# A change to a kernel

A Trainium2 kernel in Tile. Each change is traced through the code before it is run; then its result is given, and at the end why.

## The inputs

From the reference program:

~~~python
D_MODEL = 1024
BATCH = 1
SEQ = 256
DEPTH = 2
CHUNK = 64
Q_BLOCK = 128
ATTN_HEADS = 4
ATTN_WIDTH = D_MODEL // 2
ATTN_HEAD_DIM = ATTN_WIDTH // (2 * ATTN_HEADS)
POOL_WINDOWS = (2, 4, 8, 16)
POOL_GROUPS = len(POOL_WINDOWS)
POOL_WIDTH = D_MODEL // 4
POOL_GROUP_DIM = POOL_WIDTH // POOL_GROUPS
LRU_WIDTH = D_MODEL // 4
LRU_BLOCKS = 4
LRU_BLOCK_DIM = LRU_WIDTH // LRU_BLOCKS
LRU_C = 8.0
CONV_WIDTH = 4
MIX_WIDTH = ATTN_WIDTH + POOL_WIDTH + LRU_WIDTH
IN_WIDTH = 3 * ATTN_WIDTH + POOL_WIDTH + 2 * LRU_WIDTH
IN_SPLITS = (ATTN_WIDTH, 2 * ATTN_WIDTH, 3 * ATTN_WIDTH,
             3 * ATTN_WIDTH + POOL_WIDTH, 3 * ATTN_WIDTH + POOL_WIDTH + LRU_WIDTH)
D_FF = ((8 * D_MODEL // 3 + 127) // 128) * 128
N_EXPERTS = 8
TOP_K = 2
MOE_BLOCK = 256
LN_EPS = 1e-5
HEAD_NORM_EPS = 1e-5
kernel_name = 'hybrid_diffattn_pool_rglru_moe_deepnorm'
~~~

The reference program's inputs, by name, type and shape:

~~~text
x: float32 [1, 256, 1024]
w_in: float32 [2, 1024, 2304]
w_out: float32 [2, 1024, 1024]
attn_lambda: float32 [2, 4, 64]
attn_subln_g: float32 [2, 128]
pool_w: float32 [2, 4, 64, 64]
pool_scale: float32 [2, 256]
conv_w: float32 [2, 4, 256]
conv_b: float32 [2, 256]
lru_wa: float32 [2, 4, 64, 64]
lru_ba: float32 [2, 256]
lru_wi: float32 [2, 4, 64, 64]
lru_bi: float32 [2, 256]
lru_lambda: float32 [2, 256]
ln1_g: float32 [2, 1024]
ln1_b: float32 [2, 1024]
ln2_g: float32 [2, 1024]
ln2_b: float32 [2, 1024]
ffn_w_gate: float32 [1, 1024, 2816]
ffn_w_up: float32 [1, 1024, 2816]
ffn_w_down: float32 [1, 2816, 1024]
router_w: float32 [1, 1024, 8]
moe_w_gate: float32 [1, 8, 1024, 2816]
moe_w_up: float32 [1, 8, 1024, 2816]
moe_w_down: float32 [1, 8, 2816, 1024]
~~~

## The kernel

This version passes the check below.

~~~python
import math
from contextlib import ExitStack
import concourse.bass as bass
from concourse import mybir
from concourse._compat import with_exitstack
from concourse.masks import make_identity
F32 = mybir.dt.float32
F32R = mybir.dt.float32r
I32 = mybir.dt.int32
AF = mybir.ActivationFunctionType
ALU = mybir.AluOpType
AX = mybir.AxisListType
PSUM = bass.MemoryType.PSUM
P = 128
T = 256
NT = T // P
D = 1024
KD = D // P
DEPTH = 2
HEADS = 4
HD = 64
ATT = 512
LRU_C = 8.0
DFF = 2816
NE = 8
LN_EPS = 1e-5
HEAD_EPS = 1e-5
ALPHA = (2.0 * DEPTH) ** 0.25
NEG = -1.0e30
FC = 512
RAW_BUFS = 8
MORE_BUFS = 4
SPLIT_BUFS = 5
def bcast_rows(ap, offset, n):
    return bass.AP(tensor=ap.tensor, offset=ap.offset + offset, ap=[[0, P], [1, n]])
@with_exitstack
def trunk(ctx, tc, x, w_in, w_out, col_params, row_params, block_params,
          ln1_g, ln1_b, ln2_g, ln2_b, ffn_w_gate, ffn_w_up, ffn_w_down,
          router_w, moe_w_gate, moe_w_up, moe_w_down, out):
    nc = tc.nc
    vec, act, gp, pe = nc.vector, nc.scalar, nc.gpsimd, nc.tensor
    const = ctx.enter_context(tc.tile_pool(name="const", bufs=1))
    rawp = ctx.enter_context(tc.tile_pool(name="rawp", bufs=RAW_BUFS))
    hip = ctx.enter_context(tc.tile_pool(name="hip", bufs=SPLIT_BUFS))
    lop = ctx.enter_context(tc.tile_pool(name="lop", bufs=SPLIT_BUFS))
    dense = ctx.enter_context(ExitStack())
    mid = dense.enter_context(tc.tile_pool(name="mid", bufs=1))
    accp = dense.enter_context(tc.tile_pool(name="accp", bufs=4, space=PSUM))
    mmp = dense.enter_context(tc.tile_pool(name="mmp", bufs=3, space=PSUM))
    tpp = dense.enter_context(tc.tile_pool(name="tpp", bufs=1, space=PSUM))
    rings = [rawp] * RAW_BUFS
    taken = [0]
    def raw_tile(shape):
        pool = rings[taken[0] % len(rings)]
        taken[0] += 1
        raw = pool.tile(shape, F32, tag="raw", name="raw")
        return raw
    def weight(src, halves=False):
        _, na, nb = src.shape
        raw = raw_tile([P, na, nb])
        for s in (slice(0, na // 2), slice(na // 2, na)) if halves else (slice(0, na),):
            nc.sync.dma_start(raw[:, s, :], src[:, s, :])
        parts = []
        for a0 in range(0, na, na // 2):
            s = slice(a0, a0 + na // 2)
            hi = hip.tile([P, na // 2, nb], F32R, tag="hi", name="hi")
            act.copy(hi, raw[:, s, :])
            lo = lop.tile([P, na // 2, nb], F32R, tag="lo", name="lo")
            vec.tensor_sub(lo, raw[:, s, :], hi.bitcast(F32))
            parts += [(hi[:, i, :], lo[:, i, :]) for i in range(na // 2)]
        return parts
    def part(w, s):
        return w[0][:, s], w[1][:, s]
    def cols(w, c0, n):
        return w[:, c0:c0 + n].rearrange("(k p) n -> p k n", p=P)
    def rows(w, k0, n):
        return w[k0 * P:(k0 + n) * P, :].rearrange("(k p) n -> p k n", p=P)
    def split_to(hi, lo, src):
        act.copy(hi, src)
        vec.tensor_sub(lo, src, hi.bitcast(F32))
    def mm3(ps, lhs, rhs, first, last):
        (lh, ll), (rh, rl) = lhs, rhs
        pe.matmul(ps, lh, rh, start=first, stop=False)
        pe.matmul(ps, ll, rh, start=False, stop=False)
        pe.matmul(ps, lh, rl, start=False, stop=last)
    x_nat = const.tile([P, NT, D], F32, tag="x_nat", name="x_nat")
    ident = const.tile([P, P], F32, tag="ident", name="ident")
    make_identity(nc, ident)
    NPAR = 36
    base = {nm: 16 + 4 * i for i, nm in enumerate(("conv_b", "ba", "bi", "lam", "psc"))}
    par = mid.tile([P, NPAR], F32, tag="par", name="par")
    negl = mid.tile([P, DEPTH], F32, tag="negl", name="negl")
    clam = mid.tile([P, 4], F32, tag="clam", name="clam")
    gsub = mid.tile([P, DEPTH, P], F32, tag="gsub", name="gsub")
    rt_raw = const.tile([P, KD, NE], F32, tag="rt_raw", name="rt_raw")
    cnt = mid.tile([P, 2, T], F32, tag="cnt", name="cnt")
    bd = mid.tile([P, 3, DEPTH, 2, P], F32, tag="bd", name="bd")
    def pcol(nm, l, h):
        c = base[nm] + 2 * l + h
        return par[:, c:c + 1]
    def conv_col(l, j, h):
        c = (l * 4 + j) * 2 + h
        return par[:, c:c + 1]
    expo = const.tile([P, 8], F32, tag="expo", name="expo")
    gp.memset(expo, -0.5)
    def rsqrt(dst, src, scale, eps, n):
        gp.tensor_scalar(dst, src, float(scale), float(eps), op0=ALU.mult, op1=ALU.add)
        gp.tensor_tensor(dst, dst, expo[:, :n], op=ALU.pow)
    def layer_norm(ln, xs, dst, g_t, b_t, t):
        st = ln.tile([P, 2, 6], F32, tag="st", name="st", bufs=2)
        for n in range(2):
            vec.bn_stats(st[:, n, :], xs[:, n * 512:(n + 1) * 512])
        mv = ln.tile([P, 2], F32, tag="mv", name="mv", bufs=2)
        vec.bn_aggr(mv, st.rearrange("p a b -> p (a b)"))
        rs = ln.tile([P, 1], F32, tag="rs", name="rs", bufs=2)
        rsqrt(rs, mv[:, 1:2], 1.0, LN_EPS, 1)
        for n in range(2):
            s = slice(n * 512, (n + 1) * 512)
            vec.scalar_tensor_tensor(dst[:, s], xs[:, s], mv[:, 0:1], g_t[:, s], op0=ALU.subtract, op1=ALU.mult)
            vec.scalar_tensor_tensor(dst[:, s], dst[:, s], rs, b_t[:, s], op0=ALU.mult, op1=ALU.add)
    def transposed_split(tpp, src, hi, lo, t):
        for h in range(2):
            tp = tpp.tile([P, 4, P], F32, tag="tp", name="tp")
            for k in range(4):
                pe.transpose(tp[:, k, :], src[:, (4 * h + k) * P:(4 * h + k + 1) * P], ident)
            s = (slice(None), slice(4 * h, 4 * h + 4), slice(t * P, (t + 1) * P))
            split_to(hi[s], lo[s], tp)
    def gb(g, b, l):
        g_b = raw_tile([P, 2, D])
        nc.sync.dma_start(g_b[:, 0, :], bcast_rows(g, l * D, D))
        nc.sync.dma_start(g_b[:, 1, :], bcast_rows(b, l * D, D))
        return g_b[:, 0, :], g_b[:, 1, :]
    def new_xT():
        return (mid.tile([P, KD, T], F32R, tag="xh", name="xh"), mid.tile([P, KD, T], F32R, tag="xl", name="xl"))
    def project(src, c0):
        w = weight(cols(src, c0, 256))
        ps = mmp.tile([P, 2, T], F32, tag="mm", name="mm")
        for c in range(2):
            s = slice(c * P, (c + 1) * P)
            for k in range(KD):
                mm3(ps[:, c, :], part(w[k], s), (xT[0][:, k, :], xT[1][:, k, :]), k == 0, k == KD - 1)
        return ps
    def project_rows(ps, w, t):
        tok = slice(t * P, (t + 1) * P)
        for k in range(KD):
            mm3(ps, (xT[0][:, k, tok], xT[1][:, k, tok]), w[k], k == 0, k == KD - 1)
    def tmp(i, shape, name):
        tile = mid.tile(shape, F32, tag="t%d" % i, name=name)
        return tile
    few = mid.tile([P, 16], F32, tag="few", name="few")
    gp.iota(few, pattern=[[1, 16]], base=1, channel_multiplier=0, allow_small_or_imprecise_dtypes=True)
    vec.reciprocal(few, few)
    for g, w in enumerate((2, 4, 8, 16)):
        s = slice((g % 2) * 64, (g % 2) * 64 + 64)
        gp.memset(cnt[s, g // 2, :], 1.0 / w)
        gp.tensor_copy(cnt[s, g // 2, 0:w], few[s, 0:w])
    par_rows = mid.tile([NPAR, P], F32, tag="t2", name="par_rows")
    lv = mid.tile([P, DEPTH, 2, 2, HD], F32, tag="pT", name="lv")
    gp.memset(bd, 0.0)
    gp.dma_start(par_rows, col_params)
    def load_params():
        for j in range(2):
            s = slice(j * 64, (j + 1) * 64)
            nc.sync.dma_start(bd[s, :, :, :, s].rearrange("c n l h d -> c (n l h) d"),
                              block_params.rearrange("n l (h j) c d -> j c (n l h) d", j=2)[j])
        n = DEPTH * 4 * HD
        nc.sync.dma_start(lv.rearrange("p l a b d -> p (l a b d)"), bcast_rows(row_params, 0, n))
        nc.sync.dma_start(gsub.rearrange("p l d -> p (l d)"), bcast_rows(row_params, n, DEPTH * P))
        nc.sync.dma_start(rt_raw, router_w.rearrange("o (k p) e -> p (o k) e", p=P))
    def params():
        tp = tpp.tile([P, 4, P], F32, tag="tp", name="tp")
        pe.transpose(tp[:, 0, 0:NPAR], par_rows, ident[0:NPAR, 0:NPAR])
        vec.tensor_copy(par, tp[:, 0, 0:NPAR])
        lamc = par[:, base["lam"]:base["lam"] + 4]
        sp = {k: mid.tile([P, 4], F32, tag="sp" + k, name="sp" + k) for k in "atsqp"}
        act.activation(sp["a"], lamc, AF.Abs)
        act.activation(sp["t"], sp["a"], AF.Exp, scale=-1.0)
        vec.tensor_scalar_add(sp["s"], sp["t"], 2.0)
        vec.reciprocal(sp["s"], sp["s"])
        vec.tensor_mul(sp["s"], sp["s"], sp["t"])
        vec.tensor_mul(sp["q"], sp["s"], sp["s"])
        vec.tensor_scalar_mul(sp["p"], sp["q"], 1.0 / 17)
        for n in (15, 13, 11, 9, 7, 5, 3):
            vec.scalar_tensor_tensor(sp["p"], sp["p"], 1.0 / n, sp["q"], op0=ALU.add, op1=ALU.mult)
        vec.scalar_tensor_tensor(sp["p"], sp["p"], 1.0, sp["s"], op0=ALU.add, op1=ALU.mult)
        vec.tensor_scalar(sp["t"], lamc, -1.0, 0.0, op0=ALU.mult, op1=ALU.max)
        vec.scalar_tensor_tensor(sp["p"], sp["p"], 2.0, sp["t"], op0=ALU.mult, op1=ALU.add)
        vec.tensor_scalar_mul(clam, sp["p"], -LRU_C)
    def row_forms():
        lvp = mid.tile([P, DEPTH, 2, HD], F32, tag="lvp", name="lvp")
        vec.tensor_mul(lvp, lv[:, :, :, 0, :], lv[:, :, :, 1, :])
        lvs = mid.tile([P, DEPTH, 2], F32, tag="lvs", name="lvs")
        vec.reduce_sum(lvs, lvp, axis=AX.X)
        lve = mid.tile([P, DEPTH, 2], F32, tag="lve", name="lve")
        act.activation(lve, lvs, AF.Exp)
        for l in range(DEPTH):
            lam_init = 0.8 - 0.6 * math.exp(-0.3 * l)
            vec.scalar_tensor_tensor(negl[:, l:l + 1], lve[:, l, 1:2], -lam_init, lve[:, l, 0:1],
                                     op0=ALU.add, op1=ALU.subtract)
            vec.tensor_scalar_mul(gsub[:, l, :], gsub[:, l, :], 1.0 - lam_init)
    def acc_banks():
        return [[accp.tile([P, 512], F32, tag="acc", name="acc") for n in range(2)] for t in range(NT)]
    def rows_times(pa, t, lhs, w, first, last):
        tok = slice(t * P, (t + 1) * P)
        for n in range(2):
            s = slice(n * 512, (n + 1) * 512)
            for k in range(2):
                mm3(pa[t][n], (lhs[0][:, k, tok], lhs[1][:, k, tok]), part(w[k], s), first and k == 0, last and k == 1)
    def residual_norm(pa, g_t, b_t, xs, t):
        for n in range(2):
            s = slice(n * 512, (n + 1) * 512)
            vec.scalar_tensor_tensor(xs[:, t, s], x_nat[:, t, s], ALPHA, pa[t][n], op0=ALU.mult, op1=ALU.add)
        layer_norm(const, xs[:, t, :], x_nat[:, t, :], g_t, b_t, t)
    def mixer(l, mixT, then):
        v = mid.tile([P, NT, ATT], F32, tag="v", name="v")
        if l == 0:
            nc.sync.dma_start(x_nat[:, 0, :], x[0:P, :])
        w = [weight(cols(w_in[l], 2 * ATT, 256), l == 0)]
        if l == 0:
            nc.sync.dma_start(x_nat[:, 1, :], x[P:2 * P, :])
            for t in range(NT):
                transposed_split(tpp, x_nat[:, t, :], xT[0], xT[1], t)
        w += [weight(cols(w_in[l], 2 * ATT + 256, 256))]
        for t in range(NT):
            ps = mmp.tile([P, 2, 256], F32, tag="mm", name="mm")
            for c in range(2):
                project_rows(ps[:, c, :], w[c], t)
            act.copy(v[:, t, :], ps.rearrange("p a b -> p (a b)"))
            if l == 0 and t == 0:
                params()
        ps = project(w_in[l], 1792)
        xr = tmp(0, [P, 2, 3 + T], "xr")
        gp.memset(xr[:, :, 0:3], 0.0)
        act.copy(xr[:, :, 3:], ps)
        qT = mid.tile([P, HEADS, T], F32, tag="qT", name="qT")
        kT = mid.tile([P, HEADS, T], F32, tag="kT", name="kT")
        def qk(dst, c0, c):
            act.copy(dst[:, 2 * c:2 * c + 2, :], project(w_in[l], c0 + 256 * c))
        qk(qT, 0, 0)
        if l == 0:
            load_params()
        qk(kT, ATT, 0)
        if l == 0:
            row_forms()
        xc = tmp(1, [P, 2, T], "xc")
        for h in range(2):
            vec.tensor_scalar(xc[:, h, :], xr[:, h, 0:T], conv_col(l, 0, h), pcol("conv_b", l, h),
                              op0=ALU.mult, op1=ALU.add)
            for j in range(1, 4):
                vec.scalar_tensor_tensor(xc[:, h, :], xr[:, h, j:j + T], conv_col(l, j, h), xc[:, h, :],
                                         op0=ALU.mult, op1=ALU.add)
        gates = {}
        for n, nm, b in ((1, "wa", "ba"), (2, "wi", "bi")):
            pg = mmp.tile([P, 2, T], F32, tag="mm", name="mm")
            for h in range(2):
                pe.matmul(pg[:, h, :], bd[:, n, l, h, :], xc[:, h, :], start=True, stop=True)
            gt = tmp(n + 1, [P, 2, T], "gate_" + nm)
            for h in range(2):
                act.activation(gt[:, h, :], pg[:, h, :], AF.Sigmoid, bias=pcol(b, l, h))
            gates[nm] = gt
        av = tmp(4, [P, 2, T], "av")
        th = tmp(0, [P, 2, T], "th")
        for h in range(2):
            c_ = clam[:, 2 * l + h:2 * l + h + 1]
            act.activation(av[:, h, :], gates["wa"][:, h, :], AF.Exp, scale=c_)
            act.activation(th[:, h, :], gates["wa"][:, h, :], AF.Tanh, scale=c_)
        a2 = tmp(5, [P, 2, T], "a2")
        vec.tensor_mul(a2, av, av)
        vec.scalar_tensor_tensor(a2, a2, 1.0, th, op0=ALU.add, op1=ALU.mult)
        act.activation(a2, a2, AF.Sqrt, scale=-1.0)
        vec.tensor_mul(gates["wi"], gates["wi"], xc)
        vec.tensor_mul(a2, a2, gates["wi"])
        hs = tmp(2, [P, 2, T], "hs")
        for h in range(2):
            vec.tensor_tensor_scan(hs[:, h, :], av[:, h, :], a2[:, h, :], 0.0, op0=ALU.mult, op1=ALU.add)
        ps = project(w_in[l], 2048)
        xg = tmp(0, [P, 2, T], "xg")
        act.copy(xg, ps)
        gl = tmp(1, [P, 2, T], "gl")
        vec.tensor_mul(gl, xg, xg)
        vec.tensor_scalar(gl, gl, 0.044715, 1.0, op0=ALU.mult, op1=ALU.add)
        vec.tensor_mul(gl, gl, xg)
        act.activation(gl, gl, AF.Tanh, scale=math.sqrt(2.0 / math.pi))
        vec.scalar_tensor_tensor(gl, gl, 1.0, xg, op0=ALU.add, op1=ALU.mult)
        vec.scalar_tensor_tensor(gl, gl, 0.5, hs, op0=ALU.mult, op1=ALU.mult)
        split_to(mixT[0][:, 6:8, :], mixT[1][:, 6:8, :], gl)
        qk(qT, 0, 1)
        qk(kT, ATT, 1)
        probs = []
        for b in range(NT):
            ke = (b + 1) * P
            hpb = 512 // ke
            tok = slice(b * P, (b + 1) * P)
            sc = []
            for h0 in range(0, HEADS, hpb):
                for m in range(2):
                    pt = mmp.tile([P, hpb, ke], F32, tag="mm", name="sc")
                    r = slice(m * HD, (m + 1) * HD)
                    for j in range(hpb):
                        pe.matmul(pt[:, j, :], qT[r, h0 + j, tok], kT[r, h0 + j, 0:ke], start=True, stop=True)
                    sc.append((h0, m, pt))
            nm = mid.tile([P, 2, HEADS], F32, tag="nm", name="nm")
            rs = mid.tile([P, 2, HEADS], F32, tag="rs%d" % b, name="rs_")
            pr = mid.tile([P, 2, HEADS, ke], F32, tag="pr%d" % b, name="pr")
            for h0, m, pt in sc:
                hs_ = slice(h0, h0 + hpb)
                vec.memset(pt[0:64, :, ke - 64:ke], NEG)
                vec.tensor_reduce(nm[:, m, hs_], pt, axis=AX.X, op=ALU.max)
                vec.tensor_scalar_mul(nm[:, m, hs_], nm[:, m, hs_], -(HD ** -0.5))
                for j in range(hpb):
                    act.activation(pr[:, m, h0 + j, :], pt[:, j, :], AF.Exp, bias=nm[:, m, h0 + j:h0 + j + 1],
                                   scale=HD ** -0.5, accum_out=rs[:, m, h0 + j:h0 + j + 1])
            ratio = mid.tile([P, HEADS], F32, tag="ratio", name="ratio")
            vec.reciprocal(ratio, rs[:, 1, :])
            vec.scalar_tensor_tensor(ratio, ratio, negl[:, l:l + 1], rs[:, 0, :], op0=ALU.mult, op1=ALU.mult)
            vec.reciprocal(rs[:, 0, :], rs[:, 0, :])
            for h in range(HEADS):
                vec.scalar_tensor_tensor(pr[:, 0, h, :], pr[:, 1, h, :], ratio[:, h:h + 1], pr[:, 0, h, :],
                                         op0=ALU.mult, op1=ALU.add)
            probs.append((pr, rs))
        ps = project(w_in[l], 1536)
        PAD = 16
        L = PAD + T
        up = tmp(6, [P, 2, L], "up")
        gp.memset(up[:, :, 0:PAD], 0.0)
        act.copy(up[:, :, PAD:], ps)
        s2 = tmp(0, [P, 2, L], "s2")
        s4 = tmp(1, [P, 2, L], "s4")
        s8 = tmp(3, [P, L], "s8")
        s16 = tmp(4, [P, L], "s16")
        vec.tensor_add(s2[:, :, 1:L], up[:, :, 1:L], up[:, :, 0:L - 1])
        vec.tensor_add(s4[:, :, 3:L], s2[:, :, 3:L], s2[:, :, 1:L - 2])
        vec.tensor_add(s8[:, 7:L], s4[:, 1, 7:L], s4[:, 1, 3:L - 4])
        vec.tensor_add(s16[:, 15:L], s8[:, 15:L], s8[:, 7:L - 8])
        pm = tmp(5, [P, 2, T], "pm")
        vec.tensor_mul(pm[0:64, 0, :], s2[0:64, 0, PAD:], cnt[0:64, 0, :])
        vec.tensor_mul(pm[64:, 0, :], s4[64:, 0, PAD:], cnt[64:, 0, :])
        vec.tensor_mul(pm[0:64, 1, :], s8[0:64, PAD:], cnt[0:64, 1, :])
        vec.tensor_mul(pm[64:, 1, :], s16[64:, PAD:], cnt[64:, 1, :])
        vec.tensor_sub(pm, pm, up[:, :, PAD:])
        def values(b):
            pr, rs = probs[b]
            pT = mid.tile([P, NT, HEADS, P], F32, tag="pT", name="pT")
            for kt in range(b + 1):
                tp = tpp.tile([P, HEADS, P], F32, tag="tp", name="tp")
                for h in range(HEADS):
                    pe.transpose(tp[:, h, :], pr[:, 0, h, kt * P:(kt + 1) * P], ident)
                act.copy(pT[:, kt, :, :], tp)
            po = mmp.tile([P, HEADS, P], F32, tag="mm", name="mm")
            for h in range(HEADS):
                for kt in range(b + 1):
                    pe.matmul(po[:, h, :], pT[:, kt, h, :], v[:, kt, h * P:(h + 1) * P], start=(kt == 0), stop=(kt == b))
            yo = tmp(b, [P, HEADS, P], "yo")
            sq = tmp(2, [P, P], "sq")
            ms = mid.tile([P, HEADS], F32, tag="ms%d" % b, name="ms")
            for h in range(HEADS):
                act.activation(sq, po[:, h, :], AF.Square, scale=rs[:, 0, h:h + 1], accum_out=ms[:, h:h + 1])
            rr = mid.tile([P, HEADS], F32, tag="rr%d" % b, name="rr")
            rsqrt(rr, ms, 1.0 / (2 * HD), HEAD_EPS, HEADS)
            vec.tensor_mul(rr, rr, rs[:, 0, :])
            for h in range(HEADS):
                vec.scalar_tensor_tensor(yo[:, h, :], po[:, h, :], rr[:, h:h + 1], gsub[:, l, :],
                                         op0=ALU.mult, op1=ALU.mult)
            return yo
        def turn_heads(b, yo):
            tok = slice(b * P, (b + 1) * P)
            tp = tpp.tile([P, HEADS, P], F32, tag="tp", name="tp")
            for h in range(HEADS):
                pe.transpose(tp[:, h, :], yo[:, h, :], ident)
            split_to(mixT[0][:, 0:4, tok], mixT[1][:, 0:4, tok], tp)
        def pool_linear():
            pg = mmp.tile([P, 2, T], F32, tag="mm", name="mm")
            for h in range(2):
                pe.matmul(pg[:, h, :], bd[:, 0, l, h, :], pm[:, h, :], start=True, stop=True)
            for h in range(2):
                act.activation(mixT[0][:, 4 + h, :], pg[:, h, :], AF.Copy, scale=pcol("psc", l, h))
                vec.scalar_tensor_tensor(mixT[1][:, 4 + h, :], pg[:, h, :], pcol("psc", l, h),
                                         mixT[0][:, 4 + h, :].bitcast(F32), op0=ALU.mult, op1=ALU.subtract)
        pa = acc_banks()
        lhs = lambda k0: [m[:, k0:k0 + 2, :] for m in mixT]
        yo0 = values(0)
        w = weight(rows(w_out[l], 6, 2))
        for t in range(NT):
            rows_times(pa, t, lhs(6), w, True, False)
        yo1 = values(1)
        turn_heads(0, yo0)
        pool_linear()
        g_t, b_t = gb(ln1_g, ln1_b, l)
        xs = mid.tile([P, NT, D], F32, tag="pr1", name="xs")
        blocks = (0, 2, 4)
        ws = [weight(rows(w_out[l], k0, 2)) for k0 in blocks]
        for t in range(NT):
            for k0, w in zip(blocks, ws):
                rows_times(pa, t, lhs(k0), w, False, k0 == blocks[-1])
                if t == 0 and k0 == 2:
                    turn_heads(1, yo1)
            residual_norm(pa, g_t, b_t, xs, t)
            then(t)
    def dense_ffn(then):
        NCH = DFF // 256
        hTs = {}
        def hT_tile(j):
            ht = mid.tile([P, 2, 2, T], F32R, tag=("qT", "kT", "v", "pT")[j % 4], name="hT")
            hTs[j] = (ht[:, 0, :, :], ht[:, 1, :, :])
            return hTs[j]
        def up_part(j):
            pg = project(ffn_w_gate[0], 256 * j)
            sg = tmp(j % 2, [P, 2, T], "sg")
            act.activation(sg, pg, AF.Silu)
            pu = project(ffn_w_up[0], 256 * j)
            vec.tensor_mul(sg, pu, sg)
            split_to(*hT_tile(j), sg)
        def rows_part():
            piece = lambda i: (ffn_w_gate, ffn_w_up)[i % 2][0]
            ws = [weight(cols(piece(i), 256 * (i // 2), 256)) for i in range(3)]
            ps = {}
            for t in range(NT):
                for j in range(2):
                    ps[t, j] = mmp.tile([P, 2, 256], F32, tag="mm", name="mm")
                for i in range(3):
                    project_rows(ps[t, i // 2][:, i % 2, :], ws[i], t)
                rows_h(t, 0, ps[t, 0])
            w = weight(cols(piece(3), 256, 256))
            for t in range(NT):
                project_rows(ps[t, 1][:, 1, :], w, t)
                rows_h(t, 1, ps[t, 1])
        def rows_h(t, j, ps):
            hT = hT_tile(j) if t == 0 else hTs[j]
            sg = tmp(2 + 2 * j + t, [P, 2, P], "sg")
            act.activation(sg, ps[:, 0, :].rearrange("p (a b) -> p a b", a=2), AF.Silu)
            vec.tensor_mul(sg, ps[:, 1, :].rearrange("p (a b) -> p a b", a=2), sg)
            tp = tpp.tile([P, 2, P], F32, tag="tp", name="tp")
            for k in range(2):
                pe.transpose(tp[:, k, :], sg[:, k, :], ident)
            tok = slice(t * P, (t + 1) * P)
            split_to(hT[0][:, :, tok], hT[1][:, :, tok], tp)
        rows_part()
        pa = acc_banks()
        for j in range(2, NCH):
            up_part(j)
            if j < NCH - 1:
                w = weight(rows(ffn_w_down[0], 2 * (j - 2), 2))
                for t in range(NT):
                    rows_times(pa, t, hTs[j - 2], w, j == 2, False)
        g_t, b_t = gb(ln2_g, ln2_b, 0)
        xs = mid.tile([P, NT, D], F32, tag="pr1", name="xs")
        js = range(NCH - 3, NCH)
        ws = [weight(rows(ffn_w_down[0], 2 * j, 2)) for j in js]
        for t in range(NT):
            for j, w in zip(js, ws):
                rows_times(pa, t, hTs[j], w, False, j == NCH - 1)
            residual_norm(pa, g_t, b_t, xs, t)
            then(t)
    def mix_tile():
        return (mid.tile([P, KD, T], F32R, tag="mixh", name="mixh"), mid.tile([P, KD, T], F32R, tag="mixl", name="mixl"))
    xT = new_xT()
    mixT = mix_tile()
    xT_next = []
    def turn_next(t):
        if t == 0:
            xT_next.extend(new_xT())
        transposed_split(tpp, x_nat[:, t, :], *xT_next, t)
    mixer(0, mixT, turn_next)
    xT, xT_next = tuple(xT_next), []
    dense_ffn(turn_next)
    xT = tuple(xT_next)
    mixT = mix_tile()
    R = lambda nm, shape, dt=F32: mid.tile(shape, dt, tag="r_" + nm, name="r_" + nm)
    ltri = R("ltri", [P, NE, NE])
    gp.memset(ltri, 1.0)
    gp.affine_select(ltri, ltri, pattern=[[1, NE], [-1, NE]], compare_op=ALU.is_gt, fill=0.0, base=0, channel_multiplier=0)
    before = R("before", [P, P])
    gp.memset(before, 1.0)
    gp.affine_select(before, before, pattern=[[1, P]], compare_op=ALU.is_gt, fill=0.0, base=0, channel_multiplier=-1)
    ones = R("ones", [P, P])
    gp.memset(ones, 1.0)
    lg = R("lg", [P, NT, NE])
    sel = R("sel", [P, NT, NE])
    place = const.tile([P, NT, NE], F32, tag="place", name="place")
    pp = []
    def route(t):
        xr_ = mid.tile([P, KD, P], F32, tag=("xh", "xl")[t], name="xr_")
        for h in range(2):
            tp = tpp.tile([P, 4, P], F32, tag="tp", name="tp")
            for k in range(4):
                pe.transpose(tp[:, k, :], x_nat[:, t, (4 * h + k) * P:(4 * h + k + 1) * P], ident)
            act.copy(xr_[:, 4 * h:4 * h + 4, :], tp)
        pl = mmp.tile([P, NE], F32, tag="mm", name="mm")
        for k in range(KD):
            pe.matmul(pl, xr_[:, k, :], rt_raw[:, k, :], start=(k == 0), stop=(k == KD - 1))
        vec.tensor_copy(lg[:, t, :], pl)
        le = lg[:, t, :, None].to_broadcast([P, NE, NE])
        lj = lg[:, t, None, :].to_broadcast([P, NE, NE])
        c1 = R("c1", [P, NE, NE])
        c2 = R("c2", [P, NE, NE])
        rank = R("rank", [P, NE])
        vec.tensor_tensor(c1, lj, le, op=ALU.is_gt)
        vec.tensor_tensor(c2, lj, le, op=ALU.is_equal)
        vec.tensor_mul(c2, c2, ltri)
        vec.tensor_add(c1, c1, c2)
        vec.reduce_sum(rank, c1, axis=AX.X)
        vec.tensor_scalar(sel[:, t, :], rank, 2.0, None, op0=ALU.is_lt)
        p_ = mmp.tile([P, NE], F32, tag="mm", name="mm")
        if t > 0:
            pe.matmul(p_, ones, sel[:, 0, :], start=True, stop=False)
        pe.matmul(p_, before, sel[:, t, :], start=(t == 0), stop=True)
        vec.scalar_tensor_tensor(place[:, t, :], p_, 1.0, sel[:, t, :], op0=ALU.add, op1=ALU.mult)
    mixer(1, mixT, route)
    pc = mmp.tile([P, NE], F32, tag="mm", name="mm")
    for t in range(NT):
        pe.matmul(pc, ones, sel[:, t, :], start=(t == 0), stop=(t == NT - 1))
    count = const.tile([P, NE + 1], I32, tag="count", name="count")
    vec.tensor_copy(count[:, 0:NE], pc)
    cmax = R("cmax", [P, 1])
    vec.tensor_reduce(cmax, pc, axis=AX.X, op=ALU.max)
    vec.tensor_copy(count[:, NE:NE + 1], cmax)
    gate = const.tile([P, NT, NE], F32, tag="gate", name="gate")
    nmx = R("nmx", [P, NT])
    vec.tensor_reduce(nmx, lg, axis=AX.X, op=ALU.max, negate=True)
    for t in range(NT):
        act.activation(gate[:, t, :], lg[:, t, :], AF.Exp, bias=nmx[:, t:t + 1])
    vec.tensor_mul(gate, gate, sel)
    den = R("den", [P, NT])
    vec.reduce_sum(den, gate, axis=AX.X)
    vec.reciprocal(den, den)
    vec.tensor_mul(gate, gate, den[:, :, None].to_broadcast([P, NT, NE]))
    dense.close()
    moe = ctx.enter_context(ExitStack())
    psA = moe.enter_context(tc.tile_pool(name="psA", bufs=4, space=PSUM))
    psB = moe.enter_context(tc.tile_pool(name="psB", bufs=2, space=PSUM))
    psC = moe.enter_context(tc.tile_pool(name="psC", bufs=1, space=PSUM))
    psD = moe.enter_context(tc.tile_pool(name="psD", bufs=1, space=PSUM))
    more = moe.enter_context(tc.tile_pool(name="more", bufs=MORE_BUFS))
    rings += [more] * MORE_BUFS
    taken[0] = 0
    mo = moe.enter_context(tc.tile_pool(name="mo", bufs=1))
    slots = mo.tile([P, P], F32, tag="slots", name="slots")
    gp.iota(slots, pattern=[[1, P]], base=1, channel_multiplier=0, allow_small_or_imprecise_dtypes=True)
    xn = (mo.tile([P, NT, D], F32R, tag="xnh", name="xnh"), mo.tile([P, NT, D], F32R, tag="xnl", name="xnl"))
    for t in range(NT):
        split_to(xn[0][:, t, :], xn[1][:, t, :], x_nat[:, t, :])
    acc = x_nat
    act.activation(acc, x_nat, AF.Copy, scale=ALPHA)
    def places(place_cols):
        O = mo.tile([P, NT, 2, P], F32R, tag="O", name="O", bufs=2)
        OT = mo.tile([P, 2, NT, P], F32R, tag="OT", name="OT", bufs=2)
        tp = psC.tile([P, 2, NT, P], F32, tag="tp", name="tp")
        for j in range(2):
            for t in range(NT):
                vec.tensor_scalar(O[:, t, j, :], slots, place_cols[:, t, j:j + 1], None, op0=ALU.is_equal)
                pe.transpose(tp[:, j, t, :], O[:, t, j, :].bitcast(F32), ident)
        act.copy(OT, tp)
        return O, OT
    def gather(O):
        xg = (mo.tile([P, KD, 2, P], F32R, tag="xgh", name="xgh"), mo.tile([P, KD, 2, P], F32R, tag="xgl", name="xgl"))
        for k in range(0, KD, 2):
            for i in range(2):
                ps = psD.tile([P, 2, 2, P], F32, tag="sg", name="ps_g")
                for j in range(2):
                    for t in range(NT):
                        pe.matmul(ps[:, j, :, :], xn[i][:, t, (k + j) * P:(k + j + 1) * P], O[:, t, :, :],
                                  start=(t == 0), stop=(t == NT - 1))
                act.copy(xg[i][:, k:k + 2, :, :], ps)
        return xg
    chunks = [(f, min(FC, DFF - f)) for f in range(0, DFF, FC)]
    def expert_weights(e):
        return [w[0][bass.ds(e, 1), :, :].rearrange("e a b -> (e a) b") for w in (moe_w_gate, moe_w_up, moe_w_down)]
    def up_part(ws, xg, j, f, n, between=None):
        pg = psA.tile([P, FC], F32, tag="gu", name="pg")
        pu = psA.tile([P, FC], F32, tag="gu", name="pu")
        kn = 2048 // n
        for k0 in range(0, KD, kn):
            if k0 + kn == KD and between is not None:
                between()
            for ps, w_ in ((pg, ws[0]), (pu, ws[1])):
                w = weight(cols(w_[k0 * P:(k0 + kn) * P, :], f, n))
                for h in range(0, kn, kn // 2):
                    ks = range(h, h + kn // 2)
                    for k in ks:
                        for i in range(2):
                            pe.matmul(ps[:, :n], xg[i][:, k0 + k, j, :], w[k][0], start=(k0 + k + i == 0), stop=False)
                    for k in ks:
                        pe.matmul(ps[:, :n], xg[0][:, k0 + k, j, :], w[k][1], start=False, stop=(k0 + k == KD - 1))
        return pg, pu
    def glu(pg, pu, n):
        sg = mo.tile([P, FC], F32, tag="sg", name="sg", bufs=2)
        act.activation(sg[:, :n], pg[:, :n], AF.Silu)
        vec.tensor_mul(sg[:, :n], pu[:, :n], sg[:, :n])
        return sg
    def turn(f, n, hh):
        nk = n // P
        tp = psC.tile([P, 4, P], F32, tag="tp", name="tp_h")
        for k in range(nk):
            pe.transpose(tp[:, k, :], hh[:, k * P:(k + 1) * P], ident)
        hT = (mo.tile([P, 4, P], F32R, tag="hTh", name="hTh", bufs=2),
              mo.tile([P, 4, P], F32R, tag="hTl", name="hTl", bufs=2))
        split_to(hT[0][:, :nk, :], hT[1][:, :nk, :], tp[:, :nk, :])
        return hT
    def down_part(ws, py, f, n, hT):
        nk = n // P
        for k0 in range(0, nk, 2):
            w = weight(rows(ws[2], f // P + k0, 2))
            for k in range(2):
                first, last = f + k0 + k == 0, f + (k0 + k + 1) * P == DFF
                halves = [(py[nn], slice(nn * 512, (nn + 1) * 512)) for nn in range(2)]
                for i in range(2):
                    for ps, s in halves:
                        pe.matmul(ps, hT[i][:, k0 + k, :], w[k][0][:, s], start=(first and i == 0), stop=False)
                for ps, s in halves:
                    pe.matmul(ps, hT[0][:, k0 + k, :], w[k][1][:, s], start=False, stop=last)
    def y_banks():
        return [psB.tile([P, 512], F32, tag="y", name="py") for n in range(2)]
    def combine(onehot, gate_cols, py):
        yh = mo.tile([P, D], F32R, tag="yh", name="yh")
        yl = mo.tile([P, D], F32R, tag="yl", name="yl")
        for n in range(2):
            s = slice(n * 512, (n + 1) * 512)
            split_to(yh[:, s], yl[:, s], py[n])
        for t in range(NT):
            for n in range(2):
                s = slice(n * 512, (n + 1) * 512)
                ps = psD.tile([P, 512], F32, tag="sg", name="ps_c")
                pe.matmul(ps, onehot[:, t, :], yh[:, s], start=True, stop=False)
                pe.matmul(ps, onehot[:, t, :], yl[:, s], start=False, stop=True)
                vec.scalar_tensor_tensor(acc[:, t, s], ps, gate_cols[:, t, :], acc[:, t, s], op0=ALU.mult, op1=ALU.add)
    pairs = {}
    def pair(e):
        if e % 2 == 0 and e < NE:
            O, OT = places(place[:, :, e:e + 2])
            pairs[e // 2] = gather(O), OT
    pair(0)
    steps = [(e, f, n) for e in range(NE) for f, n in chunks]
    prev = None
    turned = []
    for step in steps + [None]:
        now = prev
        between = lambda: turned.append(turn(*now[1:]))
        if step is not None:
            e, f, n = step
            pgu = up_part(expert_weights(e), pairs[e // 2][0], e % 2, f, n, between if now else None)
            if f + n == DFF:
                pair(e + 1)
        else:
            between()
        if now is not None:
            e1, f1, n1, _ = now
            if f1 == 0:
                py = y_banks()
            down_part(expert_weights(e1), py, f1, n1, turned.pop())
            if f1 + n1 == DFF:
                combine(pairs[e1 // 2][1][:, e1 % 2, :, :], gate[:, :, e1:e1 + 1], py)
        if step is not None:
            prev = (e, f, n, glu(*pgu, n))
    most = nc.values_load(count[0:1, NE:NE + 1], min_val=0, max_val=T)
    with tc.If(most > P):
        vec.tensor_scalar_add(slots, slots, float(P))
        with tc.For_i(0, NE, 1) as e:
            pg_e = mo.tile([P, 2, NT, 2], F32, tag="pg_e", name="pg_e")
            for j in range(2):
                vec.tensor_copy(pg_e[:, 0, :, j:j + 1], place[:, :, bass.ds(e, 1)])
                vec.tensor_copy(pg_e[:, 1, :, j:j + 1], gate[:, :, bass.ds(e, 1)])
            O, OT = places(pg_e[:, 0, :, :])
            xg = gather(O)
            ws = expert_weights(e)
            py = y_banks()
            for f, n in chunks:
                down_part(ws, py, f, n, turn(f, n, glu(*up_part(ws, xg, 0, f, n), n)))
            combine(OT[:, 0, :, :], pg_e[:, 1, :, 0:1], py)
    g_t, b_t = gb(ln2_g, ln2_b, 1)
    for t in range(NT):
        layer_norm(const, acc[:, t, :], acc[:, t, :], g_t, b_t, t)
        nc.sync.dma_start(out[t * P:(t + 1) * P, :], acc[:, t, :])
_INS = ['x', 'w_in', 'w_out', 'col_params', 'row_params', 'block_params', 'ln1_g', 'ln1_b', 'ln2_g', 'ln2_b',
        'ffn_w_gate', 'ffn_w_up', 'ffn_w_down', 'router_w', 'moe_w_gate', 'moe_w_up', 'moe_w_down']
def kernel(**inputs):
    import numpy as _np
    import concourse.bacc as _bacc
    import concourse.tile as _tile
    from concourse.bass_utils import run_bass_kernel_spmd as _run
    nc = _bacc.Bacc("TRN2", target_bir_lowering=False, num_devices=1)
    inputs = {k: _np.asarray(v) for k, v in inputs.items()}
    inputs['col_params'] = _np.concatenate([inputs[k].reshape(-1, P) for k in (
        'conv_w', 'conv_b', 'lru_ba', 'lru_bi', 'lru_lambda', 'pool_scale')])
    inputs['row_params'] = _np.concatenate([inputs[k].reshape(-1) for k in ('attn_lambda', 'attn_subln_g')])
    inputs['block_params'] = _np.stack([inputs[k] for k in ('pool_w', 'lru_wa', 'lru_wi')])
    arrays, args = {}, []
    for name in _INS:
        a = _np.ascontiguousarray(inputs[name])
        arrays[f"in_{name}_dram"] = a
        h = nc.dram_tensor(f"in_{name}_dram", a.shape, mybir.dt.from_np(a.dtype), kind="ExternalInput").ap()
        args.append(h.rearrange("b s d -> (b s) d") if name == 'x' else h)
    o = nc.dram_tensor("out_0_dram", (1, T, D), F32, kind="ExternalOutput").ap()
    args.append(o.rearrange("b s d -> (b s) d"))
    with _tile.TileContext(nc, schedule_with_timeline_sim=True) as tc:
        trunk(tc, *args)
    r = _run(nc, [arrays], core_ids=[0])
    return r.results[0]["out_0_dram"]
~~~

## The check

Each version is built for the chip and then run in the instruction-level simulator with its race detector on. The run must end, and the outputs must be finite and agree with the reference within bounds. A version can fail by a data race, a semaphore race, a deadlock, NaN or inf, wrong values, a read of memory that it has not written, or a refusal by the build. The simulator fills memory that was never written with NaN and refuses most reads of bytes that still belong to an earlier tile. Tile gives a tile its slot at its first write; tiles of one tag take their slots in the order in which the code first writes them, while other ready work may be reordered; a deadlock over slots is found when the kernel is built. The race detector takes semaphore waits and drains, with what follows from them, as order. Queue order serves between TensorE's matmuls and transposes, except in the row-tile case below; on another engine it does not order a compute instruction's write after an earlier compute instruction's read, whatever the distance. It also counts as data races, when nothing orders them, two engines on one PSUM bank and 32-partition quadrant, reads included; two matmuls from different row tiles of one tiling mode into one bank and quadrant; and two Pool instructions in which different Q7 cores both read or both write the same 16 partitions, the cores being counted from each operand's start partition. A wait on an engine's compute instruction covers its earlier compute instructions. Most reads of SBUF or PSUM bytes last written under another tensor's name are refused, padding included.

## Change 1, to the kernel above

~~~diff
--- before.py
+++ after.py
@@ -1,5 +1,5 @@
 import math
-from contextlib import ExitStack
+from contextlib import ExitStack, nullcontext
 import concourse.bass as bass
 from concourse import mybir
 from concourse._compat import with_exitstack
@@ -28,9 +28,9 @@
 ALPHA = (2.0 * DEPTH) ** 0.25
 NEG = -1.0e30
 FC = 512
-RAW_BUFS = 8
+RAW_BUFS = 7
 MORE_BUFS = 4
-SPLIT_BUFS = 5
+SPLIT_BUFS = 6
 def bcast_rows(ap, offset, n):
     return bass.AP(tensor=ap.tensor, offset=ap.offset + offset, ap=[[0, P], [1, n]])
 @with_exitstack
@@ -78,11 +78,13 @@
     def split_to(hi, lo, src):
         act.copy(hi, src)
         vec.tensor_sub(lo, src, hi.bitcast(F32))
+    def after(instruction):
+        return tc.issue_after(instruction.ins) if instruction is not None else nullcontext()
     def mm3(ps, lhs, rhs, first, last):
         (lh, ll), (rh, rl) = lhs, rhs
         pe.matmul(ps, lh, rh, start=first, stop=False)
         pe.matmul(ps, ll, rh, start=False, stop=False)
-        pe.matmul(ps, lh, rl, start=False, stop=last)
+        return pe.matmul(ps, lh, rl, start=False, stop=last)
     x_nat = const.tile([P, NT, D], F32, tag="x_nat", name="x_nat")
     ident = const.tile([P, P], F32, tag="ident", name="ident")
     make_identity(nc, ident)
@@ -205,7 +207,8 @@
         for n in range(2):
             s = slice(n * 512, (n + 1) * 512)
             for k in range(2):
-                mm3(pa[t][n], (lhs[0][:, k, tok], lhs[1][:, k, tok]), part(w[k], s), first and k == 0, last and k == 1)
+                mm = mm3(pa[t][n], (lhs[0][:, k, tok], lhs[1][:, k, tok]), part(w[k], s), first and k == 0, last and k == 1)
+        return mm
     def residual_norm(pa, g_t, b_t, xs, t):
         for n in range(2):
             s = slice(n * 512, (n + 1) * 512)
@@ -389,9 +392,11 @@
         xs = mid.tile([P, NT, D], F32, tag="pr1", name="xs")
         blocks = (0, 2, 4)
         ws = [weight(rows(w_out[l], k0, 2)) for k0 in blocks]
+        mm = None
         for t in range(NT):
             for k0, w in zip(blocks, ws):
-                rows_times(pa, t, lhs(k0), w, False, k0 == blocks[-1])
+                with after(mm if t > 0 and k0 == blocks[0] else None):
+                    mm = rows_times(pa, t, lhs(k0), w, False, k0 == blocks[-1])
                 if t == 0 and k0 == 2:
                     turn_heads(1, yo1)
             residual_norm(pa, g_t, b_t, xs, t)
@@ -446,9 +451,11 @@
         xs = mid.tile([P, NT, D], F32, tag="pr1", name="xs")
         js = range(NCH - 3, NCH)
         ws = [weight(rows(ffn_w_down[0], 2 * j, 2)) for j in js]
+        mm = None
         for t in range(NT):
             for j, w in zip(js, ws):
-                rows_times(pa, t, hTs[j], w, False, j == NCH - 1)
+                with after(mm if t > 0 and j == js[0] else None):
+                    mm = rows_times(pa, t, hTs[j], w, False, j == NCH - 1)
             residual_norm(pa, g_t, b_t, xs, t)
             then(t)
     def mix_tile():
~~~

### Trace

1. The diff, hunk by hunk.
   - The import gains `nullcontext`.
   - `RAW_BUFS` goes 8→7 (pool `rawp`, tag `raw`, and the length of `rings`). `SPLIT_BUFS` goes 5→6 (pools `hip` and `lop`, tags `hi` and `lo`).
   - New helper `after`. `mm3` returns its last matmul.
   - `rows_times` keeps and returns that matmul. It touches banks `pa[t][n]`.
   - Mixer tail: the t=1, k0=0 call is traced under `after(mm)`.
   - Dense tail: the same for t=1, j=8.

2. Space. A raw tile is [P, 2, 1024], [P, 8, 256] or [P, 4, 512] F32: 2048 elements, 8192 bytes per partition. A `hi` or `lo` tile is half of that, 4096 bytes. The change is −8192 + 4096 + 4096 = 0 bytes, so peak use does not move in the dense or the MoE phase. PSUM pools are untouched.

3. Names. `rings = [rawp] * RAW_BUFS` has 7 entries and `rings += [more] * MORE_BUFS` makes 11. `taken[0] % len(rings)` gives 0..6 as `rawp` and 7..10 as `more`, so each pool is named exactly as often per cycle as it has slots. In `rows_times`, `mm` is bound on every path, since n and k each run over 0 and 1. `js[0]` on `range(8, 11)` is 8. `after` receives None at t=0, so the initial `mm = None` never reaches `.ins`. At t=1, `mm` is the result of the last t=0 call.

4. Can the `hi` slots deadlock now that matmul order is pinned? In the mixer tail, `ws` is three `weight(rows(w_out[l], k0, 2))` calls. Each has na=2, so the loop `range(0, 2, 1)` makes two `hi` and two `lo` tiles: h0,h1 for block 0, h2,h3 for block 2, h4,h5 for block 4. The new edge makes t=1, k0=0 wait for the last matmul of t=0, k0=4, which reads h5. The tile h0 is read again at t=1, k0=0, so it cannot be released before then. All six tiles must therefore live together.
   With five slots h5 would wait on h0, and h0 on the pinned matmul, which would be a cycle. `SPLIT_BUFS = 6` gives exactly six, and the same count holds for `lo`.

5. Are all six slots free of older holders that depend on the tail? The preceding weight is `w_out` rows 6, consumed by `rows_times(pa, t, lhs(6), w, True, False)` for both t, before the tail in code and outside the new context. Those matmuls need only `mixT` slots 6:8 and the `pa` banks. Their release frees slots for h4 and h5 without any tail matmul. The next `hi` user after the tail, `rows_part` in layer 0, takes h0's slot only after t=1, k0=0, and nothing in the tail needs that later tile.

6. Dense tail. NCH is 11. Inside the loop, j=2..9 consume `hTs[0]`..`hTs[7]`; `up_part(10)` adds no down weight. The tail uses j=8,9,10, three weights of two tiles, again six `hi` and six `lo`. The projection weights of `up_part(10)` are read only by its own matmuls, which feed `hTs[10]` and precede the tail. `hTs[8]`, `hTs[9]`, `hTs[10]` sit in tags qT, kT, v, which are three different slots. The last t=0 matmul needs `hTs[10]`, whose producer needs no t=1 matmul. No cycle appears.

7. Raw slots at seven. In each tail `gb` holds one raw tile until the second `layer_norm`. The three weights take three more, and each is freed after its `act.copy` and `vec.tensor_sub`, which need only `hi` and `lo` slots. Four of seven are in use at most for the tail itself. Later loads recycle the remaining six past the `g_b` holder, or wait for it. The final norm of a tail needs no weight tile that comes after those three weights. In `load_params` the sync DMAs go to tiles outside `rawp`. The smaller ring only reduces prefetch.

8. Does the pinned order invert another dependency? `turn_heads(1, yo1)` is traced at t=0 after k0=2 and writes `mixT[:, 0:4]` for tokens 128..255. The t=0 matmuls read tokens 0..127, while t=1, k0=0 reads the turned tokens. Both its transposes and the final t=0 matmul come without needing t=1. `lhs(4)` comes from `pool_linear`, already traced. The transpose bank `tpp` has one slot, freed by `split_to`, also independent of t=1.

9. Does the edge cover the remaining t=1 blocks? Only block 0 is inside `after`. Blocks 2 and 4 add to the same `pa[1][n]` banks, which block 0 writes first, so tracked same-bank writes keep them behind it. Even otherwise no tile would be used unsafely.

10. Accumulation. Flags are unchanged: `first` is False in both tails, and the group was opened by rows 6, or by j=2 in the dense part. Banks `pa[0][*]` and `pa[1][*]` are four separate slots of `accp`, so pinning t=1 after t=0 cannot clear another group's written bits. The Trainium skill's PSUM page says matmuls land in issue order. The reading by `residual_norm` of `pa[0][n]` while TensorE writes `pa[1][n]` is on different banks, and its waits are generated from tracked accesses. A scheduling-only edge removes none of these.

11. The callback between t=0 and t=1. `turn_next(0)` transposes normalised `x_nat[:, 0]` on TensorE; `route(0)` uses `mmp` and `tpp`. These wait on the t=0 residual, and block 0 of t=1 has an edge only to the t=0 matmul. Neither chain depends back on t=1 work.

12. Rows part and MoE. `rows_part` holds three weights, six `hi` tiles, now all resident. The MoE `up_part` and `down_part` consume each weight immediately, two tiles at a time. The `For_i` body makes 22 + 11 = 33 raw tiles over 11 ring entries, each consumed in place.

13. Forecast. The riskiest new access is the t=0 read of the sixth `hi` tile before h0 can be freed; `SPLIT_BUFS = 6` closes it. The remaining doubt is the `.ins` handle given to `issue_after`, which the printed lines do not define. A pass is expected.

Verdict before the run: it passes the check (chance of passing: 90 in 100).

### Result

The version passed the check.

## Why change 1 passed

A near version deadlocked:

~~~text
DeadlockException: Deadlock detected!
Tile raw_1555 (needed by I-1556, InstDMACopy from kernel.py::62) is waiting for a slot of tag 'raw' (without tag= or offset=, a tile's tag is its name) of pool 'rawp' (bufs=8); all of that tag's slots are held by raw_1010, raw_1157, raw_1167, raw_1177, raw_1352, raw_1431, raw_1492, raw_986.
Tile hi_1016 (needed by I-1017, InstTensorCopy from kernel.py::67) is waiting for a slot of tag 'hi' (without tag= or offset=, a tile's tag is its name) of pool 'hip' (bufs=5); all of that tag's slots are held by hi_1002, hi_1006, hi_1012, hi_992, hi_996.
[cut]
~~~

From that version to this one:

~~~diff
--- before.py
+++ after.py
@@ -29,7 +29,7 @@
 NEG = -1.0e30
 FC = 512
-RAW_BUFS = 8
+RAW_BUFS = 7
 MORE_BUFS = 4
-SPLIT_BUFS = 5
+SPLIT_BUFS = 6
 def bcast_rows(ap, offset, n):
     return bass.AP(tensor=ap.tensor, offset=ap.offset + offset, ap=[[0, P], [1, n]])
~~~

The new edge holds back the `t == 1`, `blocks[0]` matmuls until the last matmul of `t == 0`. Each `weight(rows(w_out[l], k0, 2))` makes two `hi` and two `lo` tiles. The first block's tiles are read again at `t == 1`, so they stay live until block 4 has finished its `t == 0` matmuls, which read the sixth `hi` tile. All six must be resident together. `SPLIT_BUFS = 6` allows that; the dense tail, with three weights for `range(8, 11)`, needs the same six.

The near version had `SPLIT_BUFS = 5`. Its message shows `hi_1016` waiting while `hi_992`, `hi_996`, `hi_1002`, `hi_1006` and `hi_1012` hold all five slots: the sixth waits for a release that lies behind its own consumer. Likely these are the three weights of a tail; the message does not name the blocks. The wait of `raw_1555` on eight held raw tiles is likely a consequence, with `raw_1010` kept because its second half could not be split. Raising raw slots would not open the cycle; the passing version has fewer, `RAW_BUFS = 7`. Per partition the trade is −8192 + 4096 + 4096 = 0 bytes, so space is unchanged.

The deciding rule is slot lifetime against a forced order. It follows from the code, and the near version's message confirms it. The build found that deadlock, so no program existed.

On a chip. No chip run of this version is shown, and a pass in the simulator leaves that open.

The trace in hindsight. The forecast was right. Step 4 decided it: six `hi` tiles must live together once t=1 is pinned behind t=0, five would close a cycle, and the near run shows exactly five holders and a sixth waiting. Step 6 counts the same six in the dense tail, and step 2's zero change in bytes holds on recount. The 22 + 11 = 33 raw tiles over 11 ring entries in step 12 also recount. Step 4 has one slip: the last matmul of `t == 0`, `k0 == 4` is `pe.matmul(ps, lh, rl, start=False, stop=last)`, which reads the sixth `lo` tile and not h5. The two matmuls before it into the same bank read h5, so the count of six stands for `hi` and `lo` alike. Step 13's doubt about the `.ins` handle is settled for the build, which accepted it.

To carry over. When an added issue-order edge makes a second pass over several weights wait for the end of the first pass, count every split tile that the first pass reads up to its end and the second reads again, and compare that count with the pool's `bufs`.
